# A change to a kernel

A Trainium2 kernel in raw Bass. Each change is traced through the code before it is run; then its result is given, and at the end why.

## The inputs

From the reference program:

~~~python
D_MODEL = 1024
BATCH = 1
SEQ = 512
DEPTH = 1
N_MIXERS = 4
QBLOCK = 128
NORM_EPS = 1e-6
NEG_BIG = -1e30
F32 = jnp.float32
DA_HEADS = 8
DA_HEAD_DIM = 64
DA_IN_WIDTH = 3 * DA_HEADS * 2 * DA_HEAD_DIM
NSA_HEADS = 16
NSA_KV_GROUPS = 2
NSA_HEAD_DIM = 64
NSA_QBLOCK = 64
CMP_BLOCK = 32
CMP_STRIDE = 16
CMP_HIDDEN = 256
SEL_BLOCK = 64
N_SELECT = 8
WINDOW = 512
NSA_IN_WIDTH = NSA_HEADS * NSA_HEAD_DIM + 6 * NSA_KV_GROUPS * NSA_HEAD_DIM + 3 * NSA_HEADS
GDN_HEADS = 8
GDN_HEAD_DIM = 128
GDN_CHUNK = 64
GDN_IN_WIDTH = 4 * GDN_HEADS * GDN_HEAD_DIM + 2 * GDN_HEADS
CONV_WIDTH = 4
LRU_WIDTH = D_MODEL
LRU_BLOCKS = 4
LRU_C = 8.0
N_GROUPS = 4
EXPERTS_PER_GROUP = 4
N_EXPERTS = N_GROUPS * EXPERTS_PER_GROUP
TOP_K_IN_GROUP = 2
D_EXPERT = 512
CTX_LEN = 256
GRID_W = 64
F_WIDTH = D_MODEL // 2
F_GROUPS = 4
F_GROUP_DIM = F_WIDTH // F_GROUPS
HEAD_DIM = 64
NA_WIDTH = D_MODEL - F_WIDTH
NA_HEADS = NA_WIDTH // HEAD_DIM
MIX_WIDTH = F_WIDTH + NA_WIDTH
WIN_ROWS_MAX = 8
def setup_inputs(seed=0):
    out = dict(first_inputs(seed))
    for name, value in second_inputs(seed + 1).items():
        if name != "x":
            out[name + "_2"] = value
    return out
def setup_inputs(seed=0):
    import zlib
    import numpy as np
    out = dict(_drawn_inputs(seed))
    spreads = {}
    factors = {'norm_ffn': 2.993,
     'da_q_norm': 4.668,
     'da_k_norm': 3.983,
     'da_lambda_q1': 2.874,
     'da_lambda_k2': 7.724,
     'da_subln': 3.412,
     'moe_b_group': 4.564,
     'moe_b_router': 8.0,
     'ctx_2': 2.855,
     'norm_g_2': 7.559,
     'b_ada_2': 3.702,
     'q_norm_g_2': 8.0,
     'k_norm_g_2': 8.0,
     'rel_bias_2': 40.174}
    for name, (base, spread) in spreads.items():
        noise = np.random.default_rng([zlib.crc32(name.encode()), seed]).standard_normal(out[name].shape)
        drawn = base * np.exp(spread * noise) if base else spread * noise
        out[name] = jnp.asarray(drawn.astype(out[name].dtype))
    for name, factor in factors.items():
        out[name] = (out[name] * factor).astype(out[name].dtype)
    return out
~~~

## The kernel

This version passes the check below. Parts that the changes do not touch are left out, as marked.

~~~python
from contextlib import ExitStack
import numpy as np
import concourse.bass as bass
from concourse import mybir
ALU = mybir.AluOpType
ACT = mybir.ActivationFunctionType
AX = mybir.AxisListType
F32 = mybir.dt.float32
I32 = mybir.dt.int32
U32 = mybir.dt.uint32
P = 128
SEQ, D = 512, 1024
TT = SEQ // P
KD = D // P
LAST = SEQ - P
EPS = 1e-6
HEADS, DH = 8, 64
CH = 512
QK_CHUNKS = 4
# ... lines 20 to 22 left out
EXPERTS = GROUPS * PER_GROUP
F = 512
FC = F // P
CAP, SUB = 96, 32
# ... lines 27 to 29 left out
SPILL = 10
ROWS = (SETS + SPILL) * P
CTX = 256
CT = CTX // P
GRID = 64
ROWS_G = SEQ // GRID
# ... lines 36 to 44 left out
SLOTS = 6
# ... lines 46 to 76 left out
    for name, at in (("o_raw0", 6), ("o_raw1", 10), ("o_mean", 11), ("o_norm", 12), ("oT", 14),
                     ("x_add0", 19), ("x_add1", 23)):
# ... lines 79 to 107 left out
def moe_tile(s, j):
    q, p = divmod(s, PASSES)
    return q, (4 * p + j) // PASSES
# ... lines 111 to 119 stand in the diff
FOURIER_AT = [0, 1, 3, 4, 6, 8]
OUT_AT = [10, 12, 14, 16]
# ... lines 122 to 132 left out
    for name, at in (("diag", 4), ("gate", 5)):
# ... lines 134 to 140 left out
def build(nc, ctx, A, out):
    def sb(name, shape, dt=F32):
        return ctx.enter_context(nc.sbuf_tensor(name, shape, dt))
    def sem(name):
        return ctx.enter_context(nc.semaphore(name))
    x = sb("x", [P, TT, D])
    buf_a = sb("buf_a", [P, 4096])
    buf_b = sb("buf_b", [P, 4096])
    buf_c = sb("buf_c", [P, 4096])
    buf_d = sb("buf_d", [P, 4096])
    ring = sb("ring", [P, SLOTS, 4096])
    s_buf = sb("s_buf", [P, 2, 2, 512])
    pd = sb("pd", [P, 2, 512])
    pT = sb("pT", [P, 2, 512])
    o_sb = sb("o_sb", [P, D])
# ... lines 156 to 170 left out
    qk_st = sb("qk_st", [P, 2, 3, 8])
# ... lines 172 to 207 left out
    qk_gain2 = sb("qk_gain2", [P, 2])
# ... lines 209 to 244 left out
    rden_diag = o_sb[:].rearrange("p (h g n) -> p h g n", h=2, g=4)
    q2T = buf_c[:, 0:2048].rearrange("p (g n) -> p g n", g=4)
    k2T = buf_c[:, 2048:4096].rearrange("p (g n) -> p g n", g=4)
    cx = buf_d[:, 0:2048].rearrange("p (t d) -> p t d", t=CT)
    cxT = buf_d[:, 2048:4096].rearrange("p (k n) -> p k n", k=KD)
    u = buf_d[:, 0:2048].rearrange("p (t n) -> p t n", t=TT)
# ... lines 251 to 256 stand in the diff
    ckT = ring[:, 1, 0:1024].rearrange("p (g n) -> p g n", g=4)
    cv = ring[:, 1, 1024:2048].rearrange("p (t n) -> p t n", t=CT)
    cv_kept = buf_d[:, 0:1024].rearrange("p (t n) -> p t n", t=CT)
    ngT = ring[:, 1, 2048:4096].rearrange("p (f n) -> p f n", f=4)
    rel = ring[:, 2, 0:8 * 8 * REL_W].rearrange("p (r h n) -> p r h n", r=8, h=8)
    bias = [ring[:, 3, 0:2048], ring[:, 3, 2048:4096], ring[:, 5, 2048:4096]]
# ... lines 263 to 269 left out
    v_d = nc.dram_tensor("v_d", (SEQ, W2), F32).ap()
    psum = ctx.enter_context(nc.psum_tensor("psum", [P, 8, 512], F32))
    SC = [psum[:, 0:2, :], psum[:, 2:4, :]]
    TP = [psum[:, 4, :], psum[:, 5, :]]
    MM = [psum[:, 6, :], psum[:, 7, :]]
    full = {c: [sem(f"{c}_full{i}") for i in range(2)] for c in ("sc", "tp", "mm")}
    free = {c: [sem(f"{c}_free{i}") for i in range(2)] for c in ("sc", "tp", "mm")}
    bufs = {"sc": SC, "tp": TP, "mm": MM}
    turn = {}
    count = {"sc": 0, "tp": 0, "mm": 0}
    def book(c, *key):
        turn[(c, *key)] = count[c]
        count[c] += 1
# ... lines 283 to 329 left out
        elif name in ("gate", "up"):
# ... lines 331 to 335 left out
    for i, item in enumerate(PROJ2):
        if item == ("k", 0):
            book("tp", "x3T", 0)
            book("tp", "x3T", 1)
        if x3_tile_in(*item) is not None:
            for b in range(2):
                book("tp", "x3T", 2 * x3_tile_in(*item) + b)
# ... lines 343 to 348 stand in the diff
                book("sc", "scores2", m)
            elif name == "fourier":
# ... lines 351 to 362 left out
    slot_of, loads = {}, [9, 9, 10, 10, 9, 9]
    for name, i in (("k", 4), ("v", 5), ("q", 0), ("f_in", 4), ("na_gate", 5), ("f_gate", 0),
                    ("dft_cos", 4), ("dft_sin", 4), ("w_four", 5), ("w_out0", 0), ("w_out1", 4)):
        loads[i] += 1
# ... lines 367 to 372 stand in the diff
    def filled(eng, c, n, more=0):
        eng.wait_ge(full[c][n % 2], more + (n // 2 + 1))
    def drained(eng, c, n, more=0):
        eng.wait_ge(free[c][n % 2], more + (n // 2 + 1))
    def fill(ins, c, n):
        ins.then_inc(full[c][n % 2], 1)
    def drain(ins, c, n):
        ins.then_inc(free[c][n % 2], 1)
# ... lines 381 to 383 left out
    w_landed = [sem(f"w_landed{i}") for i in range(SLOTS)]
# ... lines 385 to 391 left out
    sq_ready = sem("sq_ready")
    qk_ms_ready = sem("qk_ms_ready")
# ... lines 394 to 419 left out
    ctx_loaded = [sem(f"ctx_loaded{t}") for t in range(CT)]
# ... lines 421 to 429 left out
    cv_moved = sem("cv_moved")
    xs3_ready = sem("xs3_ready")
    v_stored = [sem(f"v_stored{b}") for b in range(2)]
    v_win_loaded = sem("v_win_loaded")
    rel_loaded = sem("rel_loaded")
    bias_ready = sem("bias_ready")
# ... lines 436 to 438 left out
    dft_ready = sem("dft_ready")
# ... lines 440 to 445 stand in the diff
    block = ctx.enter_context(nc.Block())
    @block.sync
    def _(sp):
        def load(i, src, k=KD):
            dst = ring[:, i % SLOTS, :].rearrange("p (k n) -> p k n", k=k)
            sp.dma_start(dst, src).then_inc(w_landed[i % SLOTS], 16)
# ... lines 452 to 494 left out
        def matrix(m, e):
            name = ("moe_w_gate", "moe_w_up", "moe_w_down")[m]
            src = A[name][0, e] if isinstance(e, int) else A[name][0, bass.ds(e, 1)].rearrange("a r n -> (a r) n")
# ... lines 498 to 527 left out
        with sp.If(spills > 0):
            with sp.Fori(0, SPILL) as o:
                with sp.If(spills > o):
                    e = sp.value_load(spill_i[0:1, bass.ds(o, 1)], min_val=0, max_val=EXPERTS - 1)
                    for m, (k, dst) in enumerate(((KD, ring[:, 1, :]), (KD, ring[:, 2, :]), (FC, ring[:, 1, :]))):
# ... lines 533 to 536 left out
                        sp.dma_start(dst.rearrange("p (k n) -> p k n", k=k), matrix(m, e)).then_inc(spill_w, 16)
        def load2(name, src, k=KD, n=512):
            i, _ = slot_of[name]
            sp.dma_start(ring[:, i, 0:k * n].rearrange("p (k n) -> p k n", k=k), src).then_inc(w_landed[i], 16)
        w_in2 = A["w_in_2"][0].rearrange("(k p) n -> p k n", p=P)
        for c, name in enumerate(("k", "v", "q", "f_in", "na_gate", "f_gate")):
            if c < 3:
                if c < 2:
                    filled(sp, "mm", turn["mm", "up", SETS - 1])
# ... lines 546 to 552 stand in the diff
                rel_in, run = A["rel_pad"], (ROWS_G * H2 - 1) * REL_W + 48
                for r in range(ROWS_G):
# ... lines 555 to 576 stand in the diff
        for t in range(TT):
            sp.wait_ge(out_ready, t + 1)
# ... lines 579 to 581 left out
    def _(pe):
        mm, transpose = nc.tensor.matmul, nc.tensor.transpose
        def landed(i, more=0):
            others = 1 if i >= SLOTS and i % SLOTS < 2 else 0
            pe.wait_ge(w_landed[i % SLOTS], more * 16 + 16 * (i // SLOTS + 1 - others))
        def slot(i, k=KD):
            return ring[:, i % SLOTS, :].rearrange("p (k n) -> p k n", k=k)
        def transposes(n, blocks):
            for g, block_in in enumerate(blocks):
                last = transpose(buf("tp", n)[:, g * P:(g + 1) * P], block_in, ident[:])
            fill(last, "tp", n)
# ... lines 593 to 782 left out
        def gate_or_up(m, s):
# ... lines 784 to 790 left out
            for k in range(KD):
                for j, (q, r) in enumerate(tiles):
                    rows = slice(SUB * j, SUB * (j + 1))
# ... lines 794 to 801 left out
        def down(s):
# ... lines 803 to 808 left out
            for m in range(2):
                for f in range(FC):
                    for j, (q, r) in enumerate(tiles):
                        rows = slice(SUB * j, SUB * (j + 1))
# ... lines 813 to 859 left out
        def chunk2(name, k=KD, n=512):
            i, landings = slot_of[name]
            pe.wait_ge(w_landed[i], landings)
            return ring[:, i, 0:k * n].rearrange("p (k n) -> p k n", k=k)
        def x3_transposes(t):
            pe.wait_ge(xs3_ready, t + 1)
            for b in range(2):
# ... lines 867 to 873 stand in the diff
                x3_transposes(0)
            claim(pe, "mm", n)
            w = chunk2(source[what])
            for k in range(KD):
# ... lines 878 to 890 stand in the diff
            if i >= 1 and PROJ2[i - 1] in QK2:
                j = QK2.index(PROJ2[i - 1])
                drained(pe, "mm", turn["mm", *QK2[j]])
# ... lines 894 to 899 stand in the diff
                w = chunk2(f"w_out{a}")
# ... lines 901 to 904 left out
        drained(pe, "tp", turn["tp", "qkT2", len(QK2) - 2])
        drained(pe, "tp", turn["tp", "qkT2", len(QK2) - 1])
        for s in range(MIXER_STEPS):
            for name, m in mixer_steps(s):
                c, g = divmod(m, 4)
# ... lines 910 to 915 stand in the diff
                        k = k2T[rows, g, :].rearrange("p (r w) -> p r w", w=GRID)[:, :, KEY_COL[c]:KEY_COL[c] + KC]
                        mm(buf("sc", n)[:, hh, 0:256], q, k, start=True, stop=True)
                        last = mm(buf("sc", n)[:, hh, 256:512], q, ckT[rows, g, :], start=True, stop=True)
                    fill(last, "sc", n)
                elif name == "fourier":
                    n = turn["sc", "fourier", m]
# ... lines 922 to 930 stand in the diff
                                for k in range(2):
# ... lines 932 to 955 left out
                elif name == "pT":
                    drained(pe, "sc", turn["sc", "scores2", m])
                    for hh in range(2):
                        n = turn["tp", "pT2", 2 * m + hh]
                        claim(pe, "tp", n)
                        transposes(n, [s_buf[:, m % 2, hh, b * P:(b + 1) * P] for b in range(4)])
                elif name == "pv":
# ... lines 963 to 968 stand in the diff
                    elif g == 0:
# ... lines 970 to 992 left out
    def _(act):
        S = nc.scalar
# ... lines 995 to 1000 left out
        for t in range(TT):
            act.wait_ge(x_loaded[t], 16)
            S.activation(xs[:, t, :], x[:, t, :], ACT.Square, accum_out=ssq[:, t:t + 1]).then_inc(ssq_ready, 1)
# ... lines 1004 to 1008 left out
        for i in range(UNITS_FIRST):
# ... lines 1010 to 1017 left out
            if 1 <= i <= QK_CHUNKS * TT:
# ... lines 1019 to 1024 left out
                dst, g = (qT, 0) if c < 2 else (kT, 1)
                drain(S.activation(dst[:, 4 * (c % 2):4 * (c % 2) + 4, t * P:(t + 1) * P],
                                   buf("tp", n).rearrange("p (h n) -> p h n", h=4), ACT.Copy,
                                   scale=qk_gain[:, g:g + 1]), "tp", n)
# ... lines 1029 to 1121 left out
        for name, s in moe_steps():
# ... lines 1123 to 1129 left out
            elif name == "hid":
                n = turn["tp", "hid", s]
                filled(act, "tp", n)
                drain(S.copy(hidT[:, s % 3, :], buf("tp", n)), "tp", n)
# ... lines 1134 to 1136 left out
        with act.If(spills > 0):
# ... lines 1138 to 1140 left out
            with act.Fori(0, SPILL) as o:
                with act.If(spills > o):
                    act.wait_ge(spill_pe, 4 * o + 3)
                    S.activation(sg[:, 0, :], SC[0][:, 0, :], ACT.Silu).then_inc(spill_act, 1)
                    act.wait_ge(spill_pe, 4 * o + 4)
                    S.copy(hidT[:, 0, :], TP[0]).then_inc(spill_act, 1)
                    act.wait_ge(spill_pe, 4 * o + 5)
                    act.wait_ge(spill_y, 16 * o + 16)
                    S.copy(y_sb[:, 0, :].rearrange("p (m n) -> p m n", m=2), SC[1]).then_inc(spill_act, 1)
# ... lines 1150 to 1153 left out
        S.copy(cv, cv_kept).then_inc(cv_moved, 1)
        qk_from = QK_CHUNKS * TT
        def qk_squares(j):
            n = turn["mm", *QK2[j]]
            filled(act, "mm", n)
            if j >= 2:
                act.wait_ge(qk_ms_ready, qk_from + j - 1)
            S.activation(pT[:, j % 2, :], buf("mm", n), ACT.Square).then_inc(sq_ready, 1)
# ... lines 1162 to 1167 left out
        def x3_scaled(t):
            n = turn["tp", "x3T", 2 * t]
            filled(act, "tp", n)
            for k in range(4):
# ... lines 1172 to 1177 stand in the diff
                norm3_squares(0)
            if (what, t) == ("k", 0):
                norm3_squares(1)
                x3_scaled(0)
                norm3_squares(2)
# ... lines 1183 to 1219 stand in the diff
                    n = turn["sc", "scores2", m]
                    act.wait_ge(neg_max, m + 1)
# ... lines 1222 to 1228 left out
                elif name == "fourier" and m < 4:
# ... lines 1230 to 1233 left out
                    if m < 2:
                        drain(S.copy(seqT[:, 2 * m:2 * m + 2, :], buf("sc", n)), "sc", n)
                    else:
                        S.copy(sin_part[:, 2 * (m - 2):2 * (m - 2) + 2, :], buf("sc", n)[:, :, 128:512]).then_inc(sin_ready, 1)
                elif name == "pT":
                    for hh in range(2):
                        n = turn["tp", "pT2", 2 * m + hh]
                        filled(act, "tp", n)
                        drain(S.copy(pT[:, hh, :], buf("tp", n)), "tp", n)
    @block.vector
    def _(dve):
        V = nc.vector
# ... lines 1246 to 1271 left out
        def ada_out(c):
# ... lines 1273 to 1276 left out
            if c < 4:
                dst = (mod_sh if c < 2 else mod_g)[:, :, cols]
                drain(V.tensor_tensor(dst, buf("tp", n)[:, 0:8].rearrange("p (k b) -> p b k", b=2),
                                      added.unsqueeze(1).to_broadcast([P, 2, 4]), ALU.add), "tp", n)
            else:
                drain(V.tensor_tensor(gate_col[:, cols], buf("tp", n)[:, 0:8:2], added, ALU.add), "tp", n)
# ... lines 1283 to 1308 left out
        V.scalar_tensor_tensor(out=mod_g[:], in0=mod_g[:], scalar=1.0, in1=norm_g[:].unsqueeze(1).to_broadcast([P, 2, KD]),
                               op0=ALU.add, op1=ALU.mult).then_inc(mod_ready, 1)
# ... lines 1311 to 1342 left out
                        last = V.tensor_tensor_reduce(out=s_buf[:, b, c, 0:w], in0=buf("sc", n)[:, c, 0:w],
                                                      in1=dist[:, 512 - w:512], scale=-2.0 ** -(h + 1), scalar=3.0e38,
                                                      op0=ALU.add, op1=ALU.min, accum_out=nmx[:, b, c:c + 1])
# ... lines 1346 to 1380 left out
                    drain(V.tensor_tensor(xt, xt, buf("mm", n), ALU.add), "mm", n)
# ... lines 1382 to 1397 left out
                    drain(V.tensor_copy(xT2[:, 2 * m + 1, 0:LAST], buf("tp", n)[:, 0:LAST]), "tp", n)
# ... lines 1399 to 1401 left out
        drain(V.tensor_copy(xT2[:, 4:8, LAST:SEQ], buf("tp", n).rearrange("p (k n) -> p k n", k=4)), "tp", n)
# ... lines 1403 to 1406 left out
        drain(V.tensor_tensor(logit[:], buf("mm", n)[:, 0:TT * 20].rearrange("p (t e) -> p t e", t=TT),
                              b_rt[:].unsqueeze(1).to_broadcast([P, TT, 20]), ALU.add), "mm", n)
# ... lines 1409 to 1428 left out
        link(V.scalar_tensor_tensor(out=in_group[:], in0=e_pick[:, 0], scalar=-4.0, in1=in_group[:],
                                    op0=ALU.mult, op1=ALU.add))
# ... lines 1431 to 1446 left out
        drain(V.tensor_copy(place, buf("mm", n)[:, 0:(TT + 1) * 16].rearrange("p (t e) -> p t e", e=16)), "mm", n)
# ... lines 1448 to 1458 left out
        link(V.scalar_tensor_tensor(out=slot_f[:], in0=set_f[:], scalar=-float(P), in1=at_row,
                                    op0=ALU.mult, op1=ALU.add))
# ... lines 1461 to 1467 left out
        drain(V.tensor_copy(idx[:, 0:SETS], buf("mm", n)[:, 0:SETS]), "mm", n)
# ... lines 1469 to 1475 left out
        before = s_buf[:, 0, 0, 0:SPILL * EXPERTS].rearrange("p (o e) -> p o e", o=SPILL)
# ... lines 1477 to 1517 left out
        with dve.If(spills > 0):
            with dve.Fori(0, SPILL) as o:
                with dve.If(spills > o):
# ... lines 1521 to 1528 left out
                    V.tensor_tensor(hid[:, 0, :].rearrange("p (k q) -> p q k", k=FC), by_row(sg[:, 0, :]),
                                    by_row(SC[0][:, 1, :]), ALU.mult).then_inc(spill_dve, 1)
# ... lines 1531 to 1538 left out
        qk_from = QK_CHUNKS * TT
# ... lines 1540 to 1545 left out
        def x3_scaled(t):
            n = turn["tp", "x3T", 2 * t + 1]
            filled(dve, "tp", n)
            for k in range(4, KD):
# ... lines 1550 to 1568 stand in the diff
        norm3(0)
        qk_norm(1)
        add_rows(1)
        x3_scaled(0)
# ... lines 1573 to 1575 left out
        norm3_mean(2)
        norm3(2)
# ... lines 1578 to 1594 stand in the diff
            sin_even = sin_part[:, 2 * (m - 2):2 * (m - 2) + 2, 1:128]
            sin_odd = sin_part[:, 2 * (m - 2):2 * (m - 2) + 2, 256:384]
# ... lines 1597 to 1602 left out
            drain(V.tensor_tensor(y[:, :, 257:512:2], odd[:, :, ::-1], sin_odd[:, :, ::-1], ALU.subtract), "sc", n)
        def gate_and_add(n, t, gated, signal):
            filled(dve, "sc", n)
            drain(V.tensor_tensor(gated.rearrange("p (a n) -> p a n", a=2), buf("sc", n),
                                  g_x[:].rearrange("p (a n) -> p a n", a=2), ALU.mult), "sc", n)
            drained(dve, "sc", n)
            V.tensor_tensor(x[:, t, :], x[:, t, :], gated, ALU.add).then_inc(signal, 1)
        for s in range(MIXER_STEPS):
            for name, m in mixer_steps(s):
                c, g = divmod(m, 4)
                if name == "scores":
# ... lines 1614 to 1616 left out
                    link(V.tensor_reduce(den[:, m % 2, :], buf("sc", n)[:, :, 256:512], AX.X, ALU.min))
                    for hh in range(2):
                        local = buf("sc", n)[:, hh, 0:256]
                        last = V.tensor_tensor_reduce(out=local, in0=local,
                                                      in1=bias[MASK[c]].rearrange("p (h n) -> p h n", h=H2)[:, 2 * g + hh, :],
                                                      scale=1.0, scalar=den[:, m % 2, hh:hh + 1], op0=ALU.add, op1=ALU.min,
# ... lines 1623 to 1629 left out
                    drain(V.tensor_tensor(mixT[:, 2 * (m - 4):2 * (m - 4) + 2, :], buf("sc", n),
                                          fgT[:, 2 * (m - 4):2 * (m - 4) + 2, :], ALU.mult), "sc", n)
# ... lines 1632 to 1650 left out
                    drain(V.tensor_tensor(scaled, back(buf("tp", n)), grid(ngT[:, :, :]), ALU.mult), "tp", n)
                    drained(dve, "tp", n)
                    filled(dve, "mm", n_o)
                    ins = V.tensor_tensor(grid(mixT[:, 4:8, :]), back(buf("mm", n_o)), scaled, ALU.mult)
# ... lines 1655 to 1662 left out
    def _(pool):
# ... lines 1664 to 1761 left out
        def qk_power(j):
            pool.wait_ge(qk_ms_ready, QK_CHUNKS * TT + j + 1)
# ... lines 1764 to 1773 left out
        def bias_table(i):
            shift = (16, 8, 0)[i]
            G.tensor_tensor(bias[i].rearrange("p (h r n) -> p r h n", h=H2, r=ROWS_G),
                            mask[:, i, :].unsqueeze(1).unsqueeze(1).to_broadcast([P, ROWS_G, H2, KC]),
                            rel[:, :, :, shift:shift + KC], ALU.subtract).then_inc(bias_ready, 1)
        for j in range(CT, len(QK2)):
            qk_power(j)
            if j == len(QK2) - 1:
# ... lines 1782 to 1797 stand in the diff
          "w_ada_2", "b_ada_2", "w_in_2", "w_four_2", "q_norm_g_2", "k_norm_g_2", "w_out_2"]
def _shape_constants():
    n = np.arange(SEQ)
    angle = 2 * np.pi * ((n[:, None] * n[None, :]) % SEQ) / SEQ
# ... lines 1802 to 1804 left out
    scale = (SEQ * P) ** -0.5
# ... lines 1806 to 1813 left out
def kernel(**inputs):
# ... lines 1815 to 1820 left out
    for name in _NAMES:
        a = _np.ascontiguousarray(inputs[name])
        arrays[f"in_{name}"] = a
        A[name] = nc.dram_tensor(f"in_{name}", a.shape, _mybir.dt.from_np(a.dtype), kind="ExternalInput").ap()
# ... lines 1825 to 1827 left out
    for name, a in {"rel_pad": rel_pad, **_shape_constants()}.items():
        arrays[f"in_{name}"] = a
        A[name] = nc.dram_tensor(f"in_{name}", a.shape, _mybir.dt.from_np(a.dtype), kind="ExternalInput").ap()
# ... lines 1831 to 1834 left out
~~~

## The check

Each version is built for the chip and then run in the instruction-level simulator with its race detector on. The run must end, and the outputs must be finite and agree with the reference within bounds. A version can fail by a data race, a semaphore race, a deadlock, NaN or inf, wrong values, a read of memory that it has not written, or a refusal by the build. The simulator fills memory that was never written with NaN and refuses most reads of bytes that still belong to an earlier tile. The race detector takes semaphore waits and drains, with what follows from them, as order. Queue order serves between TensorE's matmuls and transposes, except in the row-tile case below; on another engine it does not order a compute instruction's write after an earlier compute instruction's read, whatever the distance. It also counts as data races, when nothing orders them, two engines on one PSUM bank and 32-partition quadrant, reads included; two matmuls from different row tiles of one tiling mode into one bank and quadrant; and two Pool instructions in which different Q7 cores both read or both write the same 16 partitions, the cores being counted from each operand's start partition. A wait on an engine's compute instruction covers its earlier compute instructions. Most reads of SBUF or PSUM bytes last written under another tensor's name are refused, padding included.

## Change 1, to the kernel above

~~~diff
--- before.py
+++ after.py
@@ -111,9 +111,14 @@
 def moe_load(q, m, r):
     return W_MOE + 12 * q + 4 * m + r
 PROJ2 = ([("ck", t) for t in range(CT)]
-         + [(part, t) for part in ("k", "v", "q") for t in range(TT)] + [("u", t) for t in (0, 2, 1, 3)]
-         + [(part, t) for part in ("ng", "fg") for t in range(TT)])
-QK2 = [item for item in PROJ2 if item[0] in ("ck", "k", "q")]
+         + [("k", t) for t in range(TT)])
+QK2 = PROJ2 + [("q", n) for n in range(4)]
+SEVEN = ("v", "q", "u", "ng", "fg")
+HALF = SEQ // 2
+PRODUCTS = [("A11", "B11"), ("S2", "T2"), ("S1", "T1"), ("S3", "T3"), ("A12", "B21"), ("S4", "B22"), ("A22", "T4")]
+SUMS_BEHIND = [None, 1, 4, 3, 5, 6, 7]
+Q_BLOCKS = [(1, 1), (0, 0), (0, 1), (1, 0)]
+HEADS_T_BEHIND = {("v", 1): 5, ("q", 6): 6, ("q", 7): 7, ("u", 1): 8, ("u", 2): 9}
 PAIRS = TT * H2 // 2
 def x3_tile_in(what, t):
     return t + 1 if what == "k" and t < TT - 1 else None
@@ -251,6 +256,12 @@
     yT = u
     fgT = buf_d[:, 2048:4096].rearrange("p (f n) -> p f n", f=4)
     xs3 = xs
+    s_sum = buf_a[:, :].rearrange("p (s k n) -> p s k n", s=4, k=KD // 2)
+    t_sum = {what: at.rearrange("p (s k n) -> p s k n", s=2, k=KD // 2) for what, at in
+             (("v", ring[:, 3, 0:2048]), ("q", buf_d[:, 2048:4096]), ("u", ring[:, 3, 0:2048]),
+              ("ng", buf_d[:, 2048:4096]), ("fg", ring[:, 3, 2048:4096]))}
+    part = {"c11": s_buf[:, 0, 0, :], "c22": s_buf[:, 0, 1, :], "c21": s_buf[:, 1, 0, :], "c12": s_buf[:, 1, 1, :]}
+    v_half = [o_sb[:, :].rearrange("p (t n) -> p t n", t=2), buf_d[:, 0:1024].rearrange("p (t n) -> p t n", t=2)]
     x3T = hT
     v_win = buf_a[:, :].rearrange("p (i n) -> p i n", i=8)
     mixT = hT
@@ -343,6 +354,11 @@
         book("mm", *item)
         if i >= 1 and PROJ2[i - 1] in QK2:
             book("tp", "qkT2", QK2.index(PROJ2[i - 1]))
+    for what in SEVEN:
+        for step in range(1, 8):
+            if (what, step) in HEADS_T_BEHIND:
+                book("tp", "qkT2", HEADS_T_BEHIND[what, step])
+    sc_before = count["sc"]
     for s in range(MIXER_STEPS):
         for name, m in mixer_steps(s):
             if name == "scores":
@@ -367,6 +383,18 @@
         slot_of[name] = (i, 16 * loads[i])
     def buf(c, n):
         return bufs[c][n % 2]
+    x_half = {"A11": x3T[:, 0:4, 0:HALF], "A12": x3T[:, 4:8, 0:HALF], "A21": x3T[:, 0:4, HALF:SEQ],
+              "A22": x3T[:, 4:8, HALF:SEQ], **{f"S{n + 1}": s_sum[:, n] for n in range(4)}}
+    source = {"ck": "k", "k": "k", "v": "v", "q": "q", "u": "f_in", "ng": "na_gate", "fg": "f_gate"}
+    def w_half(what):
+        w = ring[:, slot_of[source[what]][0], :].rearrange("p (k n) -> p k n", k=KD)
+        lo, hi = w[:, 0:4, :], w[:, 4:8, :]
+        return {"B11": lo[:, :, 0:256], "B12": lo[:, :, 256:512], "B21": hi[:, :, 0:256], "B22": hi[:, :, 256:512],
+                "T1": t_sum[what][:, 0], "T2": t_sum[what][:, 1], "T3": lo[:, :, 256:512], "T4": lo[:, :, 0:256]}
+    def bank(j, step):
+        n = 7 * j + step - 1
+        b = sc_before % 2
+        return [SC[b][:, 0, :], SC[1 - b][:, 0, :], SC[1 - b][:, 1, :], MM[0], MM[1], SC[b][:, 1, :]][n % 6]
     def claim(eng, c, n, more=0):
         if n >= 2:
             eng.wait_ge(free[c][n % 2], more + n // 2)
@@ -440,6 +468,13 @@
     sin_ready = sem("sin_ready")
     mix_ready = sem("mix_ready")
     out_ready = sem("out_ready")
+    product_done = sem("product_done")
+    s_ready, t_ready = sem("s_ready"), sem("t_ready")
+    p1_copied = sem("p1_copied")
+    sum_done = sem("sum_done")
+    q_scaled = sem("q_scaled")
+    gate_done = sem("gate_done")
+    u_ready = sem("u_ready")
     def spill_count(eng):
         eng.wait_ge(spill_ready, 1)
         return eng.value_load(spill_i[0:1, SPILL:SPILL + 1], min_val=0, max_val=SPILL)
@@ -546,7 +581,10 @@
                 else:
                     filled(sp, "sc", turn["sc", "down", SETS - 3])
             else:
-                filled(sp, "mm", turn["mm", ("k", "v", "q")[c - 3], TT - 1])
+                if c == 3:
+                    filled(sp, "mm", turn["mm", "k", TT - 1])
+                else:
+                    sp.wait_ge(product_done, 7 * (c - 3))
             load2(name, w_in2[:, :, PARTS[name] * W2:(PARTS[name] + 1) * W2])
             if name == "f_in":
                 filled(sp, "sc", turn["sc", "down", SETS - 1])
@@ -555,22 +593,23 @@
                     sp.dma_start(ring[r * QC:(r + 1) * QC, 2, 0:run],
                                  bass.AP(tensor=rel_in.tensor, offset=(ROWS_G - 1 - r) * H2 * REL_W,
                                          ap=[[1, QC], [1, run]])).then_inc(rel_loaded, 16)
-        filled(sp, "mm", turn["mm", "u", TT - 1])
+        sp.wait_ge(product_done, 7 * 3)
         i, _ = slot_of["dft_sin"]
         for a in range(2):
             sp.dma_start(dft_in[:, a], A["dft"][a, 0:SEQ // 2, :].rearrange("(k p) n -> p k n", p=P)).then_inc(w_landed[i], 16)
-        filled(sp, "mm", turn["mm", "ng", TT - 1])
+        sp.wait_ge(product_done, 7 * 4)
         load2("w_four", A["w_four_2"][0].rearrange("(k p) n -> p k n", p=P), 4)
         for t in range(2):
-            sp.wait_ge(v_stored[t], 32)
+            sp.wait_ge(v_stored[t], 16)
         v_rows = v_d.rearrange("(r w) n -> r w n", w=GRID)
         for c in range(TT):
+            sp.wait_ge(product_done, 7 * 4 + (4 if c < TT - 1 else 6))
             for half_c in range(2):
                 for r in range(4):
                     sp.dma_start(v_win[r * KC:(r + 1) * KC, 2 * c + half_c, :],
                                  v_rows[4 * half_c + r, KEY_COL[c]:KEY_COL[c] + KC, :]).then_inc(v_win_loaded, 16)
         w_out2 = A["w_out_2"][0].rearrange("(k p) n -> p k n", p=P)
-        filled(sp, "mm", turn["mm", "fg", TT - 1])
+        sp.wait_ge(product_done, 7 * 5)
         load2("w_out0", w_out2[:, :, 0:512])
         filled(sp, "sc", turn["sc", "fourier", 1])
         load2("w_out1", w_out2[:, :, 512:1024])
@@ -867,7 +906,6 @@
                 n = turn["tp", "x3T", 2 * t + b]
                 claim(pe, "tp", n)
                 transposes(n, [xs3[:, t, k * P:(k + 1) * P] for k in range(4 * b, 4 * b + 4)])
-        source = {"ck": "k", "k": "k", "v": "v", "q": "q", "u": "f_in", "ng": "na_gate", "fg": "f_gate"}
         for i, (what, t) in enumerate(PROJ2):
             n = turn["mm", what, t]
             if (what, t) == ("k", 0):
@@ -878,13 +916,8 @@
                 tile = slice(t * P, (t + 1) * P)
                 if what == "k" and k % 4 == 0:
                     drained(pe, "tp", turn["tp", "x3T", 2 * t + k // 4])
-                if what == "ck":
-                    left, right = cxT[:, k, tile], w[:, k, :]
-                elif what in ("ng", "fg"):
-                    left, right = w[:, k, tile], x3T[:, k, :]
-                else:
-                    left, right = x3T[:, k, tile], w[:, k, :]
-                last = mm(buf("mm", n), left, right, start=(k == 0), stop=(k == KD - 1))
+                left = cxT[:, k, tile] if what == "ck" else x3T[:, k, tile]
+                last = mm(buf("mm", n), left, w[:, k, :], start=(k == 0), stop=(k == KD - 1))
                 if k == 5 and x3_tile_in(what, t) is not None:
                     x3_transposes(x3_tile_in(what, t))
             fill(last, "mm", n)
@@ -894,6 +927,52 @@
                 n = turn["tp", "qkT2", j]
                 claim(pe, "tp", n)
                 transposes(n, [pd[:, j % 2, g * P:(g + 1) * P] for g in range(4)])
+        def heads_T(j):
+            if j < len(PROJ2):
+                drained(pe, "mm", turn["mm", *QK2[j]])
+            else:
+                pe.wait_ge(q_scaled, j - len(PROJ2) + 1)
+            n = turn["tp", "qkT2", j]
+            claim(pe, "tp", n)
+            transposes(n, [pd[:, j % 2, g * P:(g + 1) * P] for g in range(4)])
+        for j, what in enumerate(SEVEN):
+            chunk2(source[what])
+            w = w_half(what)
+            if j == 0:
+                drained(pe, "sc", sc_before - 2)
+                drained(pe, "sc", sc_before - 1)
+            for step, (left, right) in enumerate(PRODUCTS, 1):
+                before, b_step = divmod(7 * j + step - 1 - 6, 7)
+                if before >= 0 and b_step == 0:
+                    pe.wait_ge(p1_copied, before + 1)
+                elif before >= 0:
+                    pe.wait_ge(sum_done, 7 * before + SUMS_BEHIND[b_step])
+                if step == 2:
+                    pe.wait_ge(t_ready, 4 * j + 2)
+                    pe.wait_ge(s_ready, 2)
+                elif step == 4:
+                    pe.wait_ge(t_ready, 4 * j + 3)
+                    pe.wait_ge(s_ready, 3)
+                    if j == 0:
+                        drained(pe, "mm", turn["mm", "k", TT - 2])
+                        drained(pe, "mm", turn["mm", "k", TT - 1])
+                elif step == 6:
+                    pe.wait_ge(s_ready, 4)
+                elif step == 7:
+                    pe.wait_ge(t_ready, 4 * j + 4)
+                out_bank = bank(j, step)
+                for a in range(2):
+                    for k in range(KD // 2):
+                        xk, wk = x_half[left][:, k, :], w[right][:, k, :]
+                        if what in ("ng", "fg"):
+                            still, moving = wk[:, a * P:(a + 1) * P], xk
+                        else:
+                            still, moving = xk[:, a * P:(a + 1) * P], wk
+                        last = mm(out_bank[:, a * 256:(a + 1) * 256], still, moving,
+                                  start=(k == 0), stop=(k == KD // 2 - 1))
+                last.then_inc(product_done, 1)
+                if (what, step) in HEADS_T_BEHIND:
+                    heads_T(HEADS_T_BEHIND[what, step])
         def out_products(n, t, first):
             claim(pe, "sc", n)
             for a in range(2):
@@ -910,6 +989,8 @@
                 if name == "scores":
                     n = turn["sc", "scores2", m]
                     claim(pe, "sc", n)
+                    if m == 0:
+                        pe.wait_ge(sum_done, 7 * 4 + 4)
                     for hh in range(2):
                         rows = slice(hh * DH, (hh + 1) * DH)
                         q = q2T[rows, g, c * P:(c + 1) * P]
@@ -922,9 +1003,9 @@
                     claim(pe, "sc", n)
                     if m < 2:
                         if m == 0:
+                            pe.wait_ge(sum_done, 7 * 4 + 5)
                             pe.wait_ge(dft_ready, 1)
-                            drained(pe, "mm", turn["mm", "u", 2])
-                            drained(pe, "mm", turn["mm", "u", 3])
+                            pe.wait_ge(u_ready, 1)
                         for b in range(2):
                             block = slice((2 * m + b) * P, (2 * m + b + 1) * P)
                             for odd in range(2):
@@ -963,6 +1044,7 @@
                     n = turn["mm", "o2", c]
                     if m == 0:
                         pe.wait_ge(v_win_loaded, 16 * 32)
+                        pe.wait_ge(sum_done, 7 * 5)
                         pe.wait_ge(cv_moved, 1)
                     if g == 0 and c < 2:
                         claim(pe, "mm", n)
@@ -1172,6 +1254,26 @@
                 last = S.activation(x3T[:, k, t * P:(t + 1) * P], buf("tp", n)[:, k * P:(k + 1) * P], ACT.Identity,
                                     bias=mod_sh[:, 0, k:k + 1], scale=mod_g[:, 0, k:k + 1])
             drain(last, "tp", n)
+        def block_squares(j, src):
+            act.wait_ge(qk_ms_ready, qk_from + j - 1)
+            S.activation(pT[:, j % 2, :], src, ACT.Square).then_inc(sq_ready, 1)
+        def heads_T(j):
+            n = turn["tp", "qkT2", j]
+            filled(act, "tp", n)
+            if j >= len(PROJ2):
+                th, ch = Q_BLOCKS[j - len(PROJ2)]
+                q_rows = q2T.rearrange("p g (c r w) -> p g c r w", c=TT, r=ROWS_G)
+                src = buf("tp", n).rearrange("p (a g r c w) -> p a g r c w", a=2, g=2, r=2, c=TT)
+                for a in range(2):
+                    for r in range(2):
+                        last = S.activation(q_rows[:, 2 * ch:2 * ch + 2, :, 2 * (2 * th + a) + r, :],
+                                            src[:, a, :, r, :, ::-1], ACT.Copy, scale=qk_gain2[:, 0:1])
+                drain(last, "tp", n)
+            else:
+                what, t = QK2[j]
+                dst = ckT if what == "ck" else k2T
+                drain(S.activation(dst[:, :, t * P:(t + 1) * P], buf("tp", n).rearrange("p (g n) -> p g n", g=4),
+                                   ACT.Copy, scale=qk_gain2[:, 1:2]), "tp", n)
         for i, (what, t) in enumerate(PROJ2):
             n = turn["mm", what, t]
             if (what, t) == ("ck", 1):
@@ -1183,37 +1285,49 @@
                 norm3_squares(3)
             if x3_tile_in(what, t) is not None:
                 x3_scaled(x3_tile_in(what, t))
-            if (what, t) in QK2:
-                qk_squares(QK2.index((what, t)))
+            qk_squares(QK2.index((what, t)))
+            if i >= 1:
+                heads_T(i - 1)
+        def summed(n):
+            act.wait_ge(sum_done, 7 * j + n)
+        def silu(n, dst, src):
+            th, ch = Q_BLOCKS[n]
+            rows = dst[:, 2 * ch:2 * ch + 2, th * HALF:(th + 1) * HALF]
+            S.activation(rows, src.rearrange("p (f n) -> p f n", f=2), ACT.Silu).then_inc(gate_done, 1)
+        for j, what in enumerate(SEVEN):
+            act.wait_ge(product_done, 7 * j + 1)
+            if j == 1:
+                act.wait_ge(sum_done, 7)
+            elif j == 2:
+                act.wait_ge(q_scaled, 2)
+            elif j == 3:
+                act.wait_ge(u_ready, 1)
+            S.copy(part["c11"], bank(j, 1)).then_inc(p1_copied, 1)
+            if what == "v":
+                heads_T(5)
+                for th in range(2):
+                    summed(6 + th)
+                    act.dma_start(v_d[th * HALF:(th + 1) * HALF, :].rearrange("(t p) n -> p t n", p=P),
+                                  v_half[th]).then_inc(v_stored[th], 16)
+            elif what == "q":
+                summed(4)
+                block_squares(6, part["c22"])
+                summed(5)
+                block_squares(7, part["c11"])
+                heads_T(6)
+                summed(6)
+                block_squares(8, part["c12"])
+                heads_T(7)
+                summed(7)
+                block_squares(9, part["c21"])
+            elif what == "u":
+                heads_T(8)
+                heads_T(9)
             else:
-                filled(act, "mm", n)
-                if what == "v":
-                    if t >= 2:
-                        act.wait_ge(v_stored[t % 2], 16)
-                    drain(S.copy(o_sb[:, (t % 2) * 512:(t % 2 + 1) * 512], buf("mm", n)), "mm", n)
-                    drained(act, "mm", n)
-                    act.dma_start(v_d[t * P:(t + 1) * P, :], o_sb[:, (t % 2) * 512:(t % 2 + 1) * 512]).then_inc(v_stored[t % 2], 16)
-                elif what == "u":
-                    if t < 2:
-                        drain(S.copy(u[:, t, :], buf("mm", n)), "mm", n)
-                else:
-                    dst = ngT if what == "ng" else fgT
-                    drain(S.activation(dst[:, t, :], buf("mm", n), ACT.Silu), "mm", n)
-            if i >= 1 and PROJ2[i - 1] in QK2:
-                j = QK2.index(PROJ2[i - 1])
-                what, t = QK2[j]
-                n = turn["tp", "qkT2", j]
-                filled(act, "tp", n)
-                if what == "q":
-                    for r in range(2):
-                        dst = q2T.rearrange("p g (c r w) -> p g c r w", c=TT, r=ROWS_G)[:, :, :, 2 * t + r, :]
-                        src = buf("tp", n).rearrange("p (g r c w) -> p g r c w", g=4, r=2, c=TT)[:, :, r, :, ::-1]
-                        last = S.activation(dst, src, ACT.Copy, scale=qk_gain2[:, 0:1])
-                    drain(last, "tp", n)
-                else:
-                    dst = ckT if what == "ck" else k2T
-                    drain(S.activation(dst[:, :, t * P:(t + 1) * P], buf("tp", n).rearrange("p (g n) -> p g n", g=4),
-                                       ACT.Copy, scale=qk_gain2[:, 1:2]), "tp", n)
+                dst = ngT if what == "ng" else fgT
+                for n, name in enumerate(("c22", "c11", "c12", "c21")):
+                    summed(4 + n)
+                    silu(n, dst, part[name])
         for s in range(MIXER_STEPS):
             for name, m in mixer_steps(s):
                 if name == "scores":
@@ -1550,19 +1664,57 @@
                 last = V.tensor_scalar(x3T[:, k, t * P:(t + 1) * P], buf("tp", n)[:, (k - 4) * P:(k - 3) * P],
                                        mod_g[:, 0, k:k + 1], mod_sh[:, 0, k:k + 1], ALU.mult, ALU.add)
             drain(last, "tp", n)
-        def qk_norm(j):
+        def qk_mean(j):
             b = j % 2
             dve.wait_ge(sq_ready, qk_from + j + 1)
             link(V.tensor_reduce(qk_st[:, b, 0, :], pT[:, b, :].rearrange("p (g d) -> p g d", d=DH), AX.X, ALU.add))
             V.tensor_scalar(qk_st[:, b, 1, :], qk_st[:, b, 0, :], 1.0 / DH, EPS, ALU.mult, ALU.add).then_inc(qk_ms_ready, 1)
+        def qk_scale(j, src):
+            b = j % 2
             dve.wait_ge(qk_rstd_ready, qk_from + j + 1)
+            if j >= 2:
+                filled(dve, "tp", turn["tp", "qkT2", j - 2])
+            return V.tensor_tensor(pd[:, b, :].rearrange("p (g d) -> p g d", d=DH),
+                                   src.rearrange("p (g d) -> p g d", d=DH),
+                                   qk_st[:, b, 2, :].unsqueeze(2).to_broadcast([P, 8, DH]), ALU.mult)
+        def qk_norm(j):
+            qk_mean(j)
             n = turn["mm", *QK2[j]]
             filled(dve, "mm", n)
-            if j >= 2:
-                filled(dve, "tp", turn["tp", "qkT2", j - 2])
-            drain(V.tensor_tensor(pd[:, b, :].rearrange("p (g d) -> p g d", d=DH),
-                                  buf("mm", n).rearrange("p (g d) -> p g d", d=DH),
-                                  qk_st[:, b, 2, :].unsqueeze(2).to_broadcast([P, 8, DH]), ALU.mult), "mm", n)
+            drain(qk_scale(j, buf("mm", n)), "mm", n)
+        def half_sum(j, n):
+            w = w_half(SEVEN[j])
+            left, right, op = {1: ("B12", "B11", ALU.subtract), 2: ("B22", "T1", ALU.subtract),
+                               3: ("B22", "B12", ALU.subtract), 4: ("B21", "T2", ALU.subtract)}[n]
+            if n == 1:
+                i, landings = slot_of[source[SEVEN[j]]]
+                dve.wait_ge(w_landed[i], landings)
+            elif n == 2:
+                dve.wait_ge(t_ready, 4 * j + 1)
+            elif n == 4:
+                dve.wait_ge(t_ready, 4 * j + 2)
+                dve.wait_ge(product_done, 7 * j + 1)
+            V.tensor_tensor(w[f"T{n}"], w[left], w[right], op).then_inc(t_ready, 1)
+        def row_sum(n):
+            left, right, op = {1: ("A21", "A22", ALU.add), 2: ("S1", "A11", ALU.subtract),
+                               3: ("A11", "A21", ALU.subtract), 4: ("A12", "S2", ALU.subtract)}[n]
+            if n == 1:
+                drained(dve, "tp", turn["tp", "x3T", 2 * (TT - 1)])
+                drained(dve, "tp", turn["tp", "x3T", 2 * (TT - 1) + 1])
+            elif n in (2, 4):
+                dve.wait_ge(s_ready, 1 if n == 2 else 2)
+            V.tensor_tensor(x_half[f"S{n}"], x_half[left], x_half[right], op).then_inc(s_ready, 1)
+        two = lambda ap: ap.rearrange("p (t n) -> p t n", t=2)
+        def block_sum(j, n, dst=None):
+            left, step, out = [("c11", 2, "c22"), ("c22", 3, "c12"), ("c22", 4, "c21"), ("c21", 3, "c22"),
+                               ("c11", 5, "c11"), ("c12", 6, "c12"), ("c21", 7, "c21")][n - 1]
+            dve.wait_ge(product_done, 7 * j + step)
+            if n == 1:
+                dve.wait_ge(p1_copied, j + 1)
+            elif n in (2, 4):
+                dve.wait_ge(sum_done, 7 * j + n - 1)
+            V.tensor_tensor(two(part[out]) if dst is None else dst, two(part[left]), two(bank(j, step)),
+                            ALU.add).then_inc(sum_done, 1)
         qk_norm(0)
         add_rows(0)
         norm3_mean(0)
@@ -1578,17 +1730,77 @@
         add_rows(3)
         norm3_mean(3)
         norm3(3)
-        for j in range(CT, len(QK2)):
-            tile = x3_tile_in(*QK2[j])
-            if tile is not None:
-                x3_scaled(tile)
-            qk_norm(j)
-        for k in range(2):
-            n = turn["mm", "u", 2 + k]
-            drained(dve, "mm", turn["mm", "u", k])
-            filled(dve, "mm", n)
-            V.tensor_tensor(u[:, 2 + k, :], u[:, k, :], buf("mm", n), ALU.subtract)
-            drain(V.tensor_tensor(u[:, k, :], u[:, k, :], buf("mm", n), ALU.add), "mm", n)
+        for t in range(TT):
+            if t < TT - 1:
+                x3_scaled(t + 1)
+            if t == TT - 2:
+                row_sum(1)
+                row_sum(2)
+            qk_norm(CT + t)
+            if t == 0:
+                half_sum(0, 1)
+            elif t == 1:
+                half_sum(0, 2)
+                half_sum(0, 3)
+            elif t == 2:
+                row_sum(3)
+                row_sum(4)
+        half_sum(0, 4)
+        block_sum(0, 1)
+        for n in (1, 2, 3):
+            half_sum(1, n)
+        for n in (2, 3):
+            block_sum(0, n)
+        dve.wait_ge(cv_moved, 1)
+        block_sum(0, 4, v_half[1][:, :, 256:512])
+        block_sum(0, 5, v_half[0][:, :, 0:256])
+        block_sum(0, 6, v_half[0][:, :, 256:512])
+        block_sum(0, 7, v_half[1][:, :, 0:256])
+        half_sum(1, 4)
+        block_sum(1, 1)
+        half_sum(2, 1)
+        block_sum(1, 2)
+        half_sum(2, 2)
+        block_sum(1, 3)
+        block_sum(1, 4)
+        half_sum(2, 3)
+        qk_mean(6)
+        block_sum(1, 5)
+        qk_scale(6, part["c22"]).then_inc(q_scaled, 1)
+        qk_mean(7)
+        block_sum(1, 6)
+        qk_scale(7, part["c11"]).then_inc(q_scaled, 1)
+        qk_mean(8)
+        block_sum(1, 7)
+        qk_scale(8, part["c12"]).then_inc(q_scaled, 1)
+        qk_mean(9)
+        qk_scale(9, part["c21"]).then_inc(q_scaled, 1)
+        half_sum(2, 4)
+        dve.wait_ge(q_scaled, 4)
+        block_sum(2, 1)
+        for n in (1, 2, 3):
+            half_sum(3, n)
+        for n in range(2, 7):
+            block_sum(2, n)
+        dve.wait_ge(sum_done, 7 * 2 + 6)
+        dve.wait_ge(v_stored[1], 16)
+        V.tensor_tensor(u[:, 0:2, 256:512], two(part["c12"]), two(part["c22"]), ALU.add)
+        V.tensor_tensor(u[:, 2:4, 256:512], two(part["c12"]), two(part["c22"]), ALU.subtract)
+        block_sum(2, 7)
+        dve.wait_ge(sum_done, 7 * 2 + 7)
+        V.tensor_tensor(u[:, 0:2, 0:256], two(part["c11"]), two(part["c21"]), ALU.add)
+        V.tensor_tensor(u[:, 2:4, 0:256], two(part["c11"]), two(part["c21"]), ALU.subtract).then_inc(u_ready, 1)
+        half_sum(3, 4)
+        dve.wait_ge(u_ready, 1)
+        block_sum(3, 1)
+        for n in (1, 2, 3):
+            half_sum(4, n)
+        for n in range(2, 8):
+            block_sum(3, n)
+        half_sum(4, 4)
+        dve.wait_ge(gate_done, 4)
+        for n in range(1, 8):
+            block_sum(4, n)
         def mirrored(m, n):
             y = yT[:, 2 * (m - 2):2 * (m - 2) + 2, :]
             even, odd = buf("sc", n)[:, :, 0:EVEN], buf("sc", n)[:, :, 256:384]
@@ -1782,16 +1994,18 @@
                 pool.wait_ge(rel_loaded, 16 * ROWS_G)
                 pool.wait_ge(second_loaded, 10 * 16)
                 link(G.tensor_scalar(mask[:], mask[:], -1.0, None, ALU.mult))
+                pool.wait_ge(product_done, 7 * 2 + 3)
                 bias_table(0)
-                bias_table(1)
                 i, landings = slot_of["dft_sin"]
                 pool.wait_ge(w_landed[i], landings)
                 G.tensor_copy(dft[:, :, 0, 0:EVEN], dft_in[:, 0, :, 0:FREQ:2])
                 G.tensor_copy(dft[:, :, 0, EVEN:256], dft_in[:, 1, :, 2:FREQ - 1:2])
                 G.tensor_copy(dft[:, :, 1, 0:ODD], dft_in[:, 0, :, 1:FREQ:2])
                 G.tensor_copy(dft[:, :, 1, ODD:256], dft_in[:, 1, :, 1:FREQ:2]).then_inc(dft_ready, 1)
-                filled(pool, "mm", turn["mm", "ng", TT - 1])
+                pool.wait_ge(product_done, 7 * 4)
                 bias_table(2)
+                pool.wait_ge(product_done, 7 * 4 + 3)
+                bias_table(1)
 _NAMES = ["x", "norm_mix", "norm_ffn", "da_w_in", "da_q_norm", "da_k_norm", "da_lambda_q1", "da_lambda_k1",
           "da_lambda_q2", "da_lambda_k2", "da_subln", "da_w_out", "moe_w_group", "moe_b_group", "moe_w_router",
           "moe_b_router", "moe_w_gate", "moe_w_up", "moe_w_down", "c_2", "ctx_2", "c_ctx_2", "norm_g_2",
~~~

### Trace

1. Hunks, in order.
- Tables: `PROJ2` keeps ck and k. v, q, u, ng and fg become seven half-size products each.
- Views: S in `buf_a`, T in ring slot 3 or `buf_d[:, 2048:4096]`, `part` in `s_buf`, `v_half` in `o_sb` and `buf_d[:, 0:1024]`.
- Booking: later `qkT2` turns; `sc_before`. Helpers `x_half`, `w_half`, `bank`.
- Eight semaphores, among them `product_done`, `s_ready`, `t_ready`, `p1_copied`, `sum_done`.
- SP: reload waits move to `product_done`; `v_stored` needs 16.
- PE: the products, `heads_T`, extra mixer waits.
- ACT: copy of product 1, squares, v stores, SiLU.
- DVE: `half_sum`, `row_sum`, `block_sum`, scaling, u sums.
- Pool: `bias_table(0)` after 17 products, table 2 after 28, table 1 after 31.

2. Algebra. S1=A21+A22, S2=S1-A11, S3=A11-A21, S4=A12-S2. T1=B12-B11, T2=B22-T1, T3=B22-B12, T4=B21-T2. `block_sum` gives c22=P1+P2, c12=c22+P3, c21=c22+P4, c22=c21+P3, c11+=P5, c12+=P6, c21+=P7. Expanding these gives the four product blocks with correct signs. Values close.

3. PSUM reuse. `bank` cycles six banks, so product n reuses the bank of product n-6. At n=6 (v step 7), divmod(0,7)=(0,0) and PE waits `p1_copied` 1. At n=16 (u step 3), divmod(10,7)=(1,3) and the wait is `sum_done` 7+3=10, the sum that reads q's P4. P3 is read by sums 2 and 4, and its entry is 4. The first use waits for the last two `sc` drains, and step 4 of v waits for both k drains on MM. Each 256-column half finishes its group before the next `start`. The Trainium skill's PSUM page says `first_mm` clears bits, not data, so the finished half survives. Bank reuse closes.

4. Weight halves. T3 is written over B12, and T1 was its reader; `half_sum(j, 2)` waited `t_ready` 4j+1, so that reader is finished. T4 is written over B11 after `product_done` 7j+1 and `t_ready` 4j+2. PE waits 4j+2, 4j+3 and 4j+4 at steps 2, 4 and 7. DVE issues each j's four sums before the next j's, so the counts name the right sums. These weight reads and writes close.

5. Deadlock through q. ACT needs `sum_done` 7 before its second c11 copy, and all v sums precede it on DVE. `qk_mean(6)` needs ACT's square after sum 11, which DVE has issued. PE's `heads_T(6)` needs `q_scaled` 1, after sum 12, and products 13 and 14 need nothing later than that. `qk_scale(8)` needs transpose 6 filled; that is behind q step 6. `heads_T(8)` and `heads_T(9)` need `q_scaled` 3 and 4, which depend on products up to 14. No cycle appears.

6. Lifetime of T in ring slot 3. For u, `("u", ring[:, 3, 0:2048])` splits into T1 in columns 0:1024 and T2 in 1024:2048. Pool's table 0 goes to `bias[0] = ring[:, 3, 0:2048]`, the same bytes, after `pool.wait_ge(product_done, 7 * 2 + 3)` = 17. Products 16 and 17 are S2·T2 and S1·T1, so PE's reads are covered. Is every other reader of T2 covered?
`half_sum(2, 4)` computes `"B21"` minus `"T2"` on DVE, so it reads columns 1024:2048. It is issued after `qk_scale(9, ...)`, and its increment takes `t_ready` to 12.

7. What does product 17 imply about `t_ready` 12? On the way to it PE waits:
- u step 1: (14-6)=8 gives (1,1), `sum_done` 8; then `heads_T(8)`, `q_scaled` 3.
- u step 2: `sum_done` 11, `t_ready` 4*2+2=10, `s_ready` 2; then `heads_T(9)`, `q_scaled` 4.
- u step 3: `sum_done` 10.
`q_scaled` 4 is raised by `qk_scale(9)`, immediately before `half_sum(2, 4)` in DVE's program. It covers earlier DVE work, not the following read. `t_ready` 12 is first awaited by PE at u step 7, product 21. No `sum_done` value of u is awaited before 17 either.

8. Could Pool have another edge? Its `qk_power(9)` waits for `qk_mean(9)`, earlier still on DVE. `rel_loaded` comes from DMAs after the f_in load, gated on products no later than v's. `second_loaded` concerns input loads. `link` on `mask` is Pool's own instruction. `bias_table` itself has no wait. Nothing orders DVE's read of ring 3, columns 1024:2048, before Pool's write of the same columns. Only the time of one DVE op against two products and a Pool start separates them; that is no ordering.

9. Same question for table 1 and fg. fg's T lies in `ring[:, 3, 2048:4096]`, which is `bias[1]`. Pool waits 31. PE's fg step 3 waits `sum_done` 24, and step 2 waits `t_ready` 18. `half_sum(4, 4)`, which reads T2, follows `block_sum(3, 7)` (sum 28) and raises `t_ready` to 20, awaited only at fg step 7. This pair is unordered as well. Table 2 lies in slot 5 and its wait of 28 covers the ng products.

10. Scratch in `s_buf`. For j=4 ACT copies product 1 into c11 after only `product_done` 29. Its own earlier `silu` for ng read c11. PE's path to product 29 waits `sum_done` 22; DVE's wait for `gate_done` 4 comes only before fg's sums. So that ACT write after read has no semaphore edge, and ACT queue order does not count by the stated rule. The removed passing lines had a DVE read of `u[:, k, :]` followed at once by an in-place write, but that write itself reads `u[:, k, :]`, while ACT's copy does not read c11, so those lines are no evidence about this pair.

11. Remaining places. `v_half[1]` waits `cv_moved`; u's first writes wait `v_stored[1]` 16. v_win over `buf_a` waits for product 32 (S3 and earlier) or 34 (S4), so S readers on PE are done. Its first chunks cover columns 0:3072, that is S1 to S3, and the last covers S4. DVE's readers of S finished before `s_ready` 4. These close.

12. Forecast: the algebra, banks and progress hold. The firmest fault is Pool's `bias_table(0)` overwriting u's T2 with no order against `half_sum(2, 4)`, certain as a missing edge on every schedule. The fg pair repeats it, and the ACT reuse of c11 ranks behind. The race detector should report a data race.

Verdict before the run: it fails with a data race (chance of passing: 8 in 100).

### Result

The version failed with a data race.

~~~text
RaceCondition: Single-core race (core 0)
WRITE(ring) without proper synchronization with prior op READ(ring) which is DVE instruction #582, but this WRITE is only synchronized with DVE instructions through #581.
Prior Instruction I-6125 : DVE TensorTensor wait:S[product_done]>=15 out=[dt.float32@ring_set+16384:[[24576, 128], [512, 4], [1, 256]]] in=[dt.float32@ring_set+18432:[[24576, 128], [512, 4], [1, 256]], dt.float32@ring_set+13312:[[24576, 128], [1, 1024]]] op=AluOpType.subtract  update:S[t_ready]++1
Current Instruction I-6761 :  PL TensorTensor wait:S[product_done]>=17 out=[dt.float32@ring_set+12288:[[24576, 128], [32, 8], [256, 8], [1, 32]]] in=[dt.float32@mask_set:[[96, 128], [0, 8], [0, 8], [1, 32]], dt.float32@ring_set+8208:[[24576, 128], [63, 64], [1, 32]]] op=AluOpType.subtract  update:S[bias_ready]++1
~~~

## Trying a fix

Steps 6 to 8 found it: READ #582 is `half_sum(2, 4)`, T2 at 13312; the Pool WRITE at 12288 knows only #581. Both tables need `t_ready`, 12 and 20 (step 9). Queue-only reuses of c11 (step 10), `s_buf` and c21 get `gate_done` and `sum_done` waits too.

~~~diff
--- before.py
+++ after.py
@@ -1329,4 +1329,5 @@
                     summed(4 + n)
                     silu(n, dst, part[name])
+                act.wait_ge(gate_done, 4 * (j - 2))
         for s in range(MIXER_STEPS):
             for name, m in mixer_steps(s):
@@ -1714,4 +1715,6 @@
             elif n in (2, 4):
                 dve.wait_ge(sum_done, 7 * j + n - 1)
+            elif n == 7:
+                dve.wait_ge(sum_done, 7 * j + 4)
             V.tensor_tensor(two(part[out]) if dst is None else dst, two(part[left]), two(bank(j, step)),
                             ALU.add).then_inc(sum_done, 1)
@@ -1996,4 +1999,5 @@
                 link(G.tensor_scalar(mask[:], mask[:], -1.0, None, ALU.mult))
                 pool.wait_ge(product_done, 7 * 2 + 3)
+                pool.wait_ge(t_ready, 4 * 2 + 4)
                 bias_table(0)
                 i, landings = slot_of["dft_sin"]
@@ -2006,4 +2010,5 @@
                 bias_table(2)
                 pool.wait_ge(product_done, 7 * 4 + 3)
+                pool.wait_ge(t_ready, 4 * 4 + 4)
                 bias_table(1)
 _NAMES = ["x", "norm_mix", "norm_ffn", "da_w_in", "da_q_norm", "da_k_norm", "da_lambda_q1", "da_lambda_k1",
~~~

The twelfth and twentieth `t_ready` increments come from the T2 readers, and neither depends on the table that waits for it. The `gate_done` and `sum_done` waits name increments already issued on the same engine, so no cycle arises. The remaining risk is in left-out lines: mixer waits on `bias_ready`, whose tables now come in the order 0, 2, 1, and reuse of `o_sb` or `s_buf`. Chance of passing: 74 in 100.

The patched version passed the check.

The run confirms the patched version as a whole, in the simulator; it was not run on a chip. The two `t_ready` waits cure the reported fault and its fg twin. The product overlap is kept; tables 0 and 1 may start later, and ACT waits for its last SiLU. No run tested the `gate_done` or c21 `sum_done` wait alone. That a mixer write on ACT reuses `s_buf` rests on left-out lines.

## Why change 1 failed

The rule comes from the message and the check: a write needs order after another engine's earlier read, and the wait must imply that reader's own completion. Of another engine's work, a count of PE's products carries only what PE had waited for by then. In the passing kernel slot 3 held no T, so this reader did not exist.

A chip is exposed too: the Trainium skill's architecture page calls unsynced concurrent access to the same memory a real hazard, and an early Pool write would corrupt T4 and u. Whether timing would hit it is not run.

The trace in hindsight. Steps 6 to 8 decided it: the bytes of T2, `t_ready` 12 and `q_scaled` 4 all hold.

Step 8 is false in "against two products and a Pool start". PE issues product 16 before `heads_T(9)` waits for `q_scaled` 4, so only product 17, after those transposes, remains: one product.

The result settles the slot 3 doubt for u. The fg pair of step 9 was not reported, since the run stopped first; the patched version orders it with `t_ready` 20. The c11 copy of step 10, after the ng `silu` read, is ordered there by `act.wait_ge(gate_done, 4 * (j - 2))`; whether the checker would report it is not run. At j = 4 the same line waits for 8, so fg's `silu` reads of `s_buf` precede ACT's mixer steps. The trace has no step for that reuse; step 11, "Remaining places", leaves it out. It also leaves out sum 7, which writes c21 after sum 4 read it.

Step 8 passed over `second_loaded`, whose loads are left out, with a guess; the message bears out the missing edge.

To carry over. When scratch shares bytes with a table that another engine writes later, list every reader of the scratch, including elementwise ones that derive further operands, and check that the writer's wait implies each reader's own completion and not just the matmuls' count.
